# A change to a kernel

A Trainium2 kernel in raw Bass. Each change is traced through the code before it is run; then its result is given, and at the end why.

## The inputs

From the reference program:

~~~python
D_MODEL = 1024
BATCH = 1
SEQ = 256
DEPTH = 2
CHUNK = 64
Q_BLOCK = 128
ROPE_BASE = 10000.0
EPS = 1e-6
MLA_HEADS = 8
MLA_NOPE = 64
MLA_ROPE = 32
MLA_V = 64
MLA_Q_LORA = 256
MLA_KV_LORA = 128
FOX_HEADS = 8
FOX_DIM = 64
RET_HEADS = 4
RET_QK = 256
RET_V = 512
N_GROUPS = 4
EXPERTS_PER_GROUP = 8
N_EXPERTS = N_GROUPS * EXPERTS_PER_GROUP
TOP_K = 2
D_EXPERT = 512
MOE_BLOCK = 128
N_EVEN = (DEPTH + 1) // 2
N_ODD = DEPTH // 2
EVEN_IN = MLA_Q_LORA + MLA_KV_LORA + MLA_ROPE + 3 * FOX_HEADS * FOX_DIM + FOX_HEADS
EVEN_MIX = MLA_HEADS * MLA_V + FOX_HEADS * FOX_DIM
ODD_IN = 2 * RET_HEADS * RET_QK + 2 * RET_HEADS * RET_V
ODD_MIX = RET_HEADS * RET_V
kernel_name = 'hybrid_mla_fox_retention_hmoe'
_drawn_inputs = setup_inputs
def setup_inputs(seed: int = 0) -> dict:
    key = jax.random.key(seed)
    ks = jax.random.split(key, 24)
    nrm = lambda k, shape, fan_in: jax.random.normal(k, shape, jnp.float32) * (fan_in ** -0.5)
    gain = lambda k, shape: 1.0 + 0.02 * jax.random.normal(k, shape, jnp.float32)
    return {
        'x': jax.random.normal(ks[0], (BATCH, SEQ, D_MODEL), jnp.float32),
        'ln_mix_e': gain(ks[1], (N_EVEN, D_MODEL)),
        'w_in_e': nrm(ks[2], (N_EVEN, D_MODEL, EVEN_IN), D_MODEL),
        'ln_q_e': gain(ks[3], (N_EVEN, MLA_Q_LORA)),
        'w_uq_e': nrm(ks[4], (N_EVEN, MLA_Q_LORA, MLA_HEADS * (MLA_NOPE + MLA_ROPE)), MLA_Q_LORA),
        'ln_kv_e': gain(ks[5], (N_EVEN, MLA_KV_LORA)),
        'w_ukv_e': nrm(ks[6], (N_EVEN, MLA_KV_LORA, MLA_HEADS * (MLA_NOPE + MLA_V)), MLA_KV_LORA),
        'b_f_e': 3.0 + 0.5 * jax.random.normal(ks[7], (N_EVEN, FOX_HEADS), jnp.float32),
        'w_out_e': nrm(ks[8], (N_EVEN, EVEN_MIX, D_MODEL), EVEN_MIX),
        'ln_mix_o': gain(ks[9], (N_ODD, D_MODEL)),
        'w_in_o': nrm(ks[10], (N_ODD, D_MODEL, ODD_IN), D_MODEL),
        'w_out_o': nrm(ks[11], (N_ODD, ODD_MIX, D_MODEL), ODD_MIX),
        'ln_ffn': gain(ks[12], (DEPTH, D_MODEL)),
        'w_rg': nrm(ks[13], (DEPTH, D_MODEL, N_GROUPS), D_MODEL),
        'b_rg': 0.01 * jax.random.normal(ks[14], (DEPTH, N_GROUPS), jnp.float32),
        'w_re': nrm(ks[15], (DEPTH, D_MODEL, N_EXPERTS), D_MODEL),
        'b_re': 0.01 * jax.random.normal(ks[16], (DEPTH, N_EXPERTS), jnp.float32),
        'w_gate': nrm(ks[17], (DEPTH, N_EXPERTS, D_MODEL, D_EXPERT), D_MODEL),
        'w_up': nrm(ks[18], (DEPTH, N_EXPERTS, D_MODEL, D_EXPERT), D_MODEL),
        'w_down': nrm(ks[19], (DEPTH, N_EXPERTS, D_EXPERT, D_MODEL), D_EXPERT),
        'ln_f': gain(ks[20], (D_MODEL,)),
    }
def setup_inputs(seed=0):
    import zlib
    import numpy as np
    out = dict(_drawn_inputs(seed))
    spreads = {}
    factors = {'ln_q_e': 3.503, 'ln_f': 8.715, 'b_rg': 3.245, 'b_re': 3.544}
    for name, (base, spread) in spreads.items():
        noise = np.random.default_rng([zlib.crc32(name.encode()), seed]).standard_normal(out[name].shape)
        drawn = base * np.exp(spread * noise) if base else spread * noise
        out[name] = __import__('jax').numpy.asarray(drawn.astype(out[name].dtype))
    for name, factor in factors.items():
        out[name] = (out[name] * factor).astype(out[name].dtype)
    return out
~~~

## The kernel

This version passes the check below. Parts that the changes do not touch are left out, as marked.

~~~python
import concourse.bass as bass
from concourse import mybir
from contextlib import ExitStack
import numpy as np
F32 = mybir.dt.float32
F32R = mybir.dt.float32r
I32 = mybir.dt.int32
ACT = mybir.ActivationFunctionType
ALU = mybir.AluOpType
AX = mybir.AxisListType
P = 128
SEQ = 256
TC = SEQ // P
D = 1024
DC = D // P
# ... lines 16 to 18 left out
QK = NOPE + ROPE
# ... lines 20 to 23 left out
RH, RQK, RV = 4, 256, 512
GROUPS, PER, EXPERTS, DE = 4, 8, 32, 512
NR = GROUPS + EXPERTS
SLOTS = 32
ROUNDS = SEQ // SLOTS
RING = 11
UNIT = 4096
EVEN_UNITS, ODD_UNITS = 7, 16
BODY_UNITS = 3 * PER
# ... lines 33 to 47 left out
    def done(self, name):
        assert self.names[self.next] == name, (name, self.names[self.next])
        self.next += 1
        return 1
    def at(self, name):
        return self.names.index(name) + 1
# ... lines 54 to 87 left out
def build(nc, x_in, ln_mix_e, w_in_e, ln_q_e, w_uq_e, ln_kv_e, w_ukv_e, b_f_e, w_out_e,
# ... lines 89 to 91 left out
    with ctx:
        def sb(name, shape, dt=F32):
            return ctx.enter_context(nc.sbuf_tensor(name, shape, dt))
        def sem(name):
            return ctx.enter_context(nc.semaphore(name))
        base = (nc.sbuf_base + 31) // 32 * 32
        AT_A = RING * UNIT
        NA = 4696
        AT_XN = AT_A + NA
        AT_CONST = AT_XN + TC * D
        AT_SMALL = AT_CONST + 384
# ... lines 103 to 105 left out
        def at(floats, name, shape, dt=F32):
            return nc.alloc_sbuf_tensor_at(name, shape, dt, offset=base + 4 * floats)[tuple(slice(None) for _ in shape)]
        ring = at(0, "ring", [P, RING, UNIT])
        xn = at(AT_XN, "xn", [P, TC, D])
        const = at(AT_CONST, "const", [P, NFIXED])
        small = at(AT_SMALL, "small", [P, 1008])
        def C(name, rows=P):
# ... lines 113 to 148 left out
        gain_o = at(9 * UNIT + 2048, "gain_odd", [P, D])
        vr = at(9 * UNIT + 3072, "vr", [P, TC, RV])
        sg = at(10 * UNIT, "sg", [P, TC, RV])
        yr = at(10 * UNIT + 1024, "yr", [P, TC, RV])
        yh = at(10 * UNIT + 2048, "y_high", [P, TC, 4, P], F32R)
        yl = at(10 * UNIT + 3072, "y_low", [P, TC, 4, P], F32R)
        xg = at(AT_A, "xg", [P, DC, 4 * SLOTS])
        sel = at(AT_A + 1024, "sel", [P, TC, PER, SLOTS])
        gsel = at(AT_A + 1536, "gsel", [P, TC, PER, SLOTS])
        act_g = at(AT_A + 2048, "act_g", [P, P])
        hid = at(AT_A + 2176, "hid", [P, P])
        hidT = at(AT_A + 2304, "hidT", [P, 4, SLOTS])
        ye = at(AT_A + 2432, "ye", [P, D])
        gT = at(AT_A + 3456, "gT", [P, SEQ])
        asg = at(AT_A + 3712, "asg", [P, TC, GROUPS, PER])
        gates = at(AT_A + 3776, "gates", [P, TC, EXPERTS])
        place = at(AT_A + 3840, "place", [P, TC, EXPERTS])
# ... lines 166 to 171 stand in the diff
        ones = cut(1)
        all_ones = ones.broadcast_to([P, P])
# ... lines 174 to 179 left out
        std = cut(2)
        rstd = cut(2)
# ... lines 182 to 215 left out
        total = ctx.enter_context(nc.psum_tensor("total", [P, TC, D], F32))
        acc = [total[:, i // 2, (i % 2) * 512:(i % 2 + 1) * 512] for i in range(4)]
        wk = [ctx.enter_context(nc.psum_tensor(f"wk{i}", [P, 512], F32)) for i in range(4)]
# ... lines 219 to 222 left out
        gain_in = [sem(f"gain{b}_loaded") for b in range(2)]
# ... lines 224 to 228 left out
        moe_here = [[sem(f"moe{l}_slot{s}_loaded") for s in range(RING)] for l in range(2)]
# ... lines 230 to 235 left out
        act_s = sem("act_steps")
        dve_s = sem("dve_steps")
# ... lines 238 to 241 left out
        rounds_set = [sem(f"rounds{l}_set") for l in range(2)]
        stored = sem("out_stored")
# ... lines 244 to 250 stand in the diff
        odd_drained = [sem(f"odd_bank{b}_drained") for b in range(4)]
        O = {n: sem(f"o_{n}") for n in ("qT_done", "kT_done", "v_done", "sT_done", "sg_done", "y_done", "yT_done",
                                        "sq_done", "std_done",
                                        "ms_done", "rs_done", "ra_done", "yh_done", "out0", "out1")}
        def norm_steps(e):
            chunks = range(TC)
            transposed = [f"{e}:xT{i}" for i in range(4)]
            if e in ("ffn0", "ffn1"):
                return {"pe": transposed, "dve": [f"{e}:xa0", f"{e}:xn0", f"{e}:xa1", f"{e}:xn1", f"{e}:xT3", f"{e}:rs", f"{e}:lg"],
                        "act": [f"{e}:{s}" for s in ("sb0", "ms0", "sa0", "std0", "sb1", "ms1", "xT0", "xT1", "sa1", "xT2", "std1", "xs0", "xs1")]}
# ... lines 261 to 267 stand in the diff
            drains = [[f"{e}:xT{b}" for b in range(k, 4, 2)] for k in range(2)]
            return {"act": act + drains[0], "dve": dve + drains[1], "pe": transposed}
        N = {e: norm_steps(e) for e in ("mix0", "ffn0", "mix1", "ffn1", "fin")}
# ... lines 271 to 277 left out
        PE = Steps(N["mix0"]["pe"] + ["Z0", "Z1", "QF0", "CQ", "CK", "QF1", "QA0", "QB0", "QA1", "QB1",
# ... lines 279 to 286 left out
        A = Steps(N["mix0"]["act"] + ["exh0", "exh1", "Z0", "Z1", "sq4", "std4", "QF0", "CQ", "kpe", "zabs", "zexp", "zln",
                                      "QF1", "QA0", "QB0", "QA1", "QB1", "KN0", "KN2", "VM0", "QT0", "QT2"]
                  + att_act + N["ffn0"]["act"] + router_act(0) + N["mix1"]["act"] + N["ffn1"]["act"] + router_act(1)
                  + N["fin"]["act"])
# ... lines 291 to 296 left out
        V = Steps(N["mix0"]["dve"] + ["exl0", "exl1", "zlog", "ms4", "cqn", "kpe", "CK", "logf",
                                      "rope0", "rope1", "KN1", "KN3", "VM1", "KF0", "QT1", "QT3"] + att_dve
                  + N["ffn0"]["dve"] + router_dve(0) + N["mix1"]["dve"]
                  + N["ffn1"]["dve"] + router_dve(1) + N["fin"]["dve"])
# ... lines 301 to 320 left out
        MOE_UNITS = GROUPS * BODY_UNITS
# ... lines 322 to 350 left out
        def _(sp):
            x_v = x_in.rearrange("b (c p) d -> p (b c) d", p=P)
            for c in range(TC):
                sp.dma_start(x[:, c, :], x_v[:, c, :]).then_inc(x_in_sem[c], 16)
            sp.dma_start(gain_e[:, :], ln_mix_e[0:1, :].broadcast_to([P, D])).then_inc(first_gain_in, 16)
            sp.dma_start(const[:, :], consts[:, 0:NFIXED]).then_inc(const_in, 16)
            w = w_in_e[0].rearrange("(p c) n -> p c n", c=DC)
            sp.dma_start(z_w[:, :, 0:FQ], w[:, :, 0:FQ]).then_inc(even_here[0], 16)
            sp.dma_start(z_w[:, :, FQ:ZC], w[:, :, FQ + 3 * FW:]).then_inc(even_here[0], 16)
            def load_even(u):
                sp.dma_start(wide(1 + u), w[:, :, FQ + u * FW:FQ + (u + 1) * FW]).then_inc(even_here[1 + u], 16)
            load_even(0)
            sp.dma_start(uq_w, w_uq_e[0].rearrange("(c p) n -> p c n", p=P)).then_inc(even_here[4], 16)
            sp.dma_start(ukv_w, w_ukv_e[0]).then_inc(even_here[4], 16)
            load_even(1)
            load_even(2)
            sp.dma_start(masks[:, :], consts[:, NFIXED:]).then_inc(masks_in, 16)
            wo = w_out_e[0].rearrange("(u c p) n -> u p c n", u=2, c=4)
            sp.wait_ge(pe_s, PE.at("Z1"))
            sp.wait_ge(ready, 5)
            sp.dma_start(tall(EVEN_SLOT[6]), wo[1]).then_inc(even_here[6], 16)
            sp.wait_ge(pe_s, PE.at("QF1"))
            sp.dma_start(tall(EVEN_SLOT[5]), wo[0]).then_inc(even_here[5], 16)
            gate_v = w_gate.rearrange("l e (p c) n -> (l e) p (c n)", c=DC)
            up_v = w_up.rearrange("l e (p c) n -> (l e) p (c n)", c=DC)
# ... lines 376 to 383 stand in the diff
                    sp.wait_ge(moe_used[l], u + 1)
                    load_expert_part(l, u)
                sp.wait_ge(rounds_set[l], 1)
                n = sp.value_load(rounds[0:1, l:l + 1], min_val=1, max_val=ROUNDS)
                with sp.If(n > 1):
                    with sp.Fori(1, n) as r:
                        for u in range(MOE_UNITS):
                            before = u + 1 if u >= RING else unit_used(last_unit(l, moe_slot(l, u)))
                            sp.wait_ge(moe_used[l], r * MOE_UNITS + before)
# ... lines 393 to 395 left out
            for u in (0, 1, 2, 3, 4, 5, 6, 8, 7, 9, 10):
                sp.wait_ge(pe_s, PE.at(left_at[u]))
# ... lines 398 to 401 left out
            def load_odd(j):
# ... lines 403 to 409 left out
                elif kind == "wo":
                    sp.dma_start(tall(s), wo2[h]).then_inc(odd_here[s], 16)
                else:
                    first = 2 * RH * RQK + (RH * RV if kind == "g" else 0)
                    sp.dma_start(wide(s), wi[:, :, h * RV + first:(h + 1) * RV + first]).then_inc(odd_here[s], 16)
            def moe0_left(slot):
                sp.wait_ge(moe_used[0], n0 * MOE_UNITS + unit_used(last_unit(0, slot)))
            moe0_left(9)
            sp.dma_start(gain_o[:, :], ln_mix_o[0:1, :].broadcast_to([P, D])).then_inc(gain_in[0], 16)
            for j in range(4):
                moe0_left(odd_parts(j)[1])
                load_odd(j)
                if j == 0:
                    sp.dma_start(odd[:, :], consts_odd).then_inc(odd_in, 16)
# ... lines 424 to 426 left out
            for j in range(4, ODD_UNITS):
                sp.wait_ge(odd_used, 2 + j - 3)
                load_odd(j)
            for u, used in zip(range(3, RING - 1), (13, 14, 15, 15, 16, 16, 16)):
                sp.wait_ge(odd_used, 2 + used)
                load_expert_part(1, u)
            sp.wait_ge(dve_s, V.at("ffn1:xn1"))
            load_expert_part(1, RING - 1)
            n1 = rest_of_experts(1)
            sp.wait_ge(moe_used[1], n1 * MOE_UNITS + unit_used(last_unit(1, 9)))
            sp.dma_start(gain_o[:, :], ln_f[None, :].broadcast_to([P, D])).then_inc(gain_in[0], 16)
# ... lines 438 to 443 stand in the diff
        def _(pool):
            def bcast(ap, n):
# ... lines 446 to 449 left out
            stage_g = ring[:, 0, DC * ZC:DC * (ZC + 2 * GROUPS)].rearrange("p (l n) -> p l n", l=2)
            stage_e = ring[:, 0, DC * (ZC + 2 * GROUPS):DC * (ZC + 2 * NR)].rearrange("p (l n) -> p l n", l=2)
            pool.dma_start(br[:, 0, 0:GROUPS], bcast(b_rg[0:1, :], GROUPS)).then_inc(small_in, 16)
            pool.dma_start(br[:, 1, 0:GROUPS], bcast(b_rg[1:2, :], GROUPS)).then_inc(small_in, 16)
            pool.dma_start(br[:, 0, GROUPS:], bcast(b_re[0:1, :], EXPERTS)).then_inc(small_in, 16)
            pool.dma_start(br[:, 1, GROUPS:], bcast(b_re[1:2, :], EXPERTS)).then_inc(small_in, 16)
# ... lines 456 to 467 left out
            pool.wait_ge(dve_s, V.at("mix0:xn1"))
            pool.dma_start(gain_e[:, :], bcast(ln_ffn[0:1, :], D)).then_inc(gain_in[1], 16)
# ... lines 470 to 493 left out
            pool.wait_ge(dve_s, V.at("mix1:xn1"))
            pool.dma_start(gain_o[:, :], bcast(ln_ffn[1:2, :], D)).then_inc(gain_in[1], 16)
            gating(1)
        @block.tensor
        def _(pe):
            ident = C("ident")
            def every_eighth(v, k):
                return v.rearrange("p (a b) -> p b a", b=DC)[:, k, :]
            def transposed_norm(e):
                for c in range(TC):
                    pe.wait_ge(dve_s, V.at(f"{e}:xn{c}"))
# ... lines 505 to 513 left out
            def tok(c):
                return slice(c * P, (c + 1) * P)
            def split_project(dst, stat, mov, split=None, pieces=2, n=DC, first=True, last_one=True, passed=None):
                for k in range(n):
# ... lines 518 to 525 left out
                    last = nc.tensor.matmul(dst, sl, mh, start=False, stop=(k == n - 1 and last_one),
                                            skip_group_check=True)
# ... lines 528 to 554 left out
            def feature_major(u, m, bank):
                hi, lo = (shaped(part[s_], UNIT, DC) for s_ in even_parts(u))
                cols = slice(m * P, (m + 1) * P)
# ... lines 558 to 662 left out
            def even_out(u, c, hf, first, n):
                hi, lo = (shaped(part[s_], UNIT, 4) for s_ in even_parts(5 + u))
                cols = slice(hf * 512, (hf + 1) * 512)
# ... lines 666 to 672 left out
            def value_rows(c, quarters):
                hi, lo = (shaped(part[s_], UNIT, DC) for s_ in even_parts(3))
                for k in range(2 * quarters[0], 2 * quarters[-1] + 2):
                    if k % 2 == 0:
                        even_half(3)(k // 2)
                    for n, (st, mv) in enumerate(((exh, hi), (exh, lo), (exl, hi))):
                        last = nc.tensor.matmul(acc[2 if c == 0 else 0][:, :], st[:, k, tok(c)], mv[:, k, :],
                                                start=(k == 0 and n == 0), stop=(k == DC - 1 and n == 2),
                                                skip_group_check=True)
# ... lines 682 to 758 left out
            for k in range(1, 3):
                for c in range(TC):
                    for hf in range(2):
                        even_out(1, c, hf, k, 1)
# ... lines 763 to 765 left out
            def experts(l):
                m = M[l]
                e_ = f"ffn{l}"
                transposed_norm(e_)
                pe.wait_ge(ready, 5)
                for c in range(TC):
# ... lines 772 to 780 stand in the diff
                nc.tensor.matmul(wk[2][:, 0:32], all_ones, a_[0], start=True, stop=False)
                nc.tensor.matmul(wk[2][:, 0:32], all_ones, a_[1], start=False, stop=True).then_inc(pe_s, PE.done(f"ct{l}"))
# ... lines 783 to 785 left out
                keep_running(2)
                for n in ("y_ready", "combined"):
# ... lines 788 to 791 left out
                with pe.Fori(0, nr) as r:
                    for i in range(GROUPS):
                        it = r * GROUPS + i
# ... lines 795 to 809 stand in the diff
                            quad = e // 4
                            if e % 4 == 0:
                                pe.wait_ge(m["g_copied"], it * 2 + (quad + 1))
                                for half in range(2):
                                    b = wk[2 - half]
                                    for k in range(4):
                                        for c in range(TC):
                                            last = nc.tensor.matmul(
                                                b[:, k * P:(k + 1) * P], every_eighth(xn[:, c, :], 4 * half + k),
                                                sel[:, c, 4 * quad:4 * quad + 4, :].rearrange("p e s -> p (e s)"),
# ... lines 820 to 822 left out
                            def up_or_gate(part):
                                here(3 * e + part)
                                w_ = wide(moe_slot(l, i * BODY_UNITS + 3 * e + part))
                                for k in range(DC):
                                    if part == 0 and e % 4 == 0 and k % 4 == 0:
                                        pe.wait_ge(m[f"xg_copied{k // 4}"], it * 2 + (quad + 1))
# ... lines 829 to 834 left out
                            if e % 4 == 0:
                                pe.wait_ge(m["gsel_ready"], it + 1)
                                for c in range(TC):
                                    last = nc.tensor.matmul(
# ... lines 839 to 845 stand in the diff
                            pe.sem_inc(moe_used[l], 1)
                            here(3 * e + 2)
# ... lines 848 to 853 stand in the diff
                                                            start=(k == 0), stop=(k == 3))
# ... lines 855 to 861 stand in the diff
            pe.sem_inc(odd_used, 2)
            def fill(name, hp):
# ... lines 864 to 866 left out
            def parts(kind, hp):
                j = ODD_ORDER.index((kind, hp))
                hi, lo = (shaped(part[s_], UNIT, 4 if kind == "wo" else DC) for s_ in odd_parts(j))
# ... lines 870 to 874 left out
            def qk(hp, between=None):
                hi, lo, quarter = parts("qk", hp)
                for j, name in enumerate("qk"):
                    b, f = fill(name, hp)
                    for m_ in range(2):
                        if between and (j, m_) == (1, 1):
                            between(hp - 1)
                        cols = slice(j * RQK + m_ * P, j * RQK + (m_ + 1) * P)
# ... lines 883 to 913 left out
            def turn(hp):
# ... lines 915 to 920 left out
            def out_proj(hp):
                hi, lo, quarter = parts("wo", hp)
                for c in range(TC):
                    pe.wait_ge(O["yT_done"], (2 * hp + c + 1))
                    for hf in range(2):
                        cols = slice(hf * 512, (hf + 1) * 512)
# ... lines 927 to 946 left out
        def _(act):
# ... lines 948 to 953 left out
            def preload(function):
                k = warmed[0]
                warmed[0] += 1
                nc.scalar.activation(warm[:, 1 + k:2 + k], warm[:, 0:1], function)
            def root_mean(e, c, junk):
                src = x[:, c, :] if e == "mix0" else total[:, c, :]
# ... lines 960 to 966 left out
            def norm_stats(e, arrived):
                for c in range(TC):
                    arrived(c)
                    root_mean(e, c, xn[:, c, :])
                    root(e, c)
# ... lines 972 to 983 left out
            def high(u_slot, h_slot, n, first, done, pieces=2, which=None):
                for i in range(pieces) if which is None else (which,):
                    if i == 0:
                        first()
                    cols = slice(i * n // pieces, (i + 1) * n // pieces)
# ... lines 989 to 1001 left out
            norm_stats("mix0", lambda c: act.wait_ge(x_in_sem[c], 16))
# ... lines 1003 to 1045 left out
            for c in range(TC):
                for i, name in enumerate(("QA", "QB")):
                    act.wait_ge(pe_s, PE.at(f"{name}{c}"))
                    nc.scalar.activation(q_tok[:, c, i * 384:(i + 1) * 384], wk[banks[f"{name}{c}"]][:, 0:384], ACT.Copy,
                                         scale=QK ** -0.5).then_inc(act_s, A.done(f"{name}{c}"))
# ... lines 1051 to 1078 left out
            for a in range(16):
                if a == 3:
# ... lines 1081 to 1085 left out
                    nc.scalar.activation(vf[:, 0, :], acc[2], ACT.Copy).then_inc(act_s, A.done("VF0"))
# ... lines 1087 to 1096 left out
            def experts(l, arrived):
# ... lines 1098 to 1100 left out
                def upper_squares(c):
                    arrived(c)
                    if c:
                        act.wait_ge(act_s, A.at(f"{e_}:sa0"))
# ... lines 1105 to 1134 left out
                preload(ACT.Silu)
                act.wait_ge(rounds_set[l], 1)
                nr = act.value_load(rounds[0:1, l:l + 1], min_val=1, max_val=ROUNDS)
                with act.Fori(0, nr) as r:
                    for i in range(GROUPS):
                        it = r * GROUPS + i
                        for e in range(PER):
                            n_ = it * PER + e
                            if e % 4 == 0:
                                act.wait_ge(m["gath_ready"], it * 4 + (e // 2 + 1))
                                nc.scalar.activation(xg[:, 0:4, :],
                                                     wk[2][:, :].rearrange("p (c s) -> p c s", c=4), ACT.Copy
                                                     ).then_inc(m["xg_copied0"], 1)
                            act.wait_ge(m["gu_ready"], n_ + 1)
# ... lines 1149 to 1162 stand in the diff
                h_slot, s_ = odd_parts(j)
                def first():
                    here = sum(32 if ODD_ORDER[n][0] == "qk" else 16 for n in range(j % 4, j + 1, 4))
                    act.wait_ge(odd_here[s_], here)
                    if j < 2:
                        act.wait_ge(moe_used[0], nr0 * MOE_UNITS + unit_used(last_unit(0, h_slot)))
                    else:
                        act.wait_ge(odd_used, j + 1)
                high(s_, h_slot, UNIT, first, odd_high, 4)
            odd_high_of(0)
# ... lines 1173 to 1179 stand in the diff
                root_mean("mix1", c, yr[:, :, :].rearrange("p c n -> p (c n)"))
                act.wait_ge(act_s, A.at(f"mix1:sa{c}"))
            nc.scalar.activation(std, ss, ACT.Sqrt, scale=1.0 / D, bias=eps[:, 0:1]
                                 ).then_inc(act_s, A.done("mix1:std"))
            preload(ACT.Silu)
# ... lines 1185 to 1188 left out
            def values(hp):
                for c in range(TC):
                    b, d = got(f"v{c}", hp)
                    act.wait_ge(dve_s, V.at("mix1:rs"))
                    ins = nc.scalar.activation(vr[:, c, :], b[:, :], ACT.Copy, scale=row_r2[:, c:c + 1])
# ... lines 1194 to 1196 left out
            def gate(hp):
                for c in range(TC):
                    b, d = got(f"g{c}", hp)
                    nc.scalar.activation(sg[:, c, :], b[:, :], ACT.Silu, scale=row_r[:, c:c + 1]).then_inc(d, 1)
                    act.wait_ge(d, (odd_use(f"g{c}", hp)[1] + 2))
                    act.sem_inc(O["sg_done"], 1)
            def stats(hp):
# ... lines 1204 to 1208 left out
                nc.scalar.activation(std, ms, ACT.Sqrt).then_inc(O["std_done"], 1)
# ... lines 1210 to 1220 left out
            for h in range(RH):
# ... lines 1222 to 1224 left out
                if h < RH - 1:
                    odd_high_of(4 * h + 5)
                    odd_high_of(4 * h + 6)
                    values(h + 1)
                    odd_high_of(4 * h + 7)
# ... lines 1230 to 1237 stand in the diff
            def link(ins):
                links[0] += 1
                ins.then_inc(chain_v, 1)
                dve.wait_ge(chain_v, links[0])
            tt, ts, stt = nc.vector.tensor_tensor, nc.vector.tensor_scalar, nc.vector.scalar_tensor_tensor
            def norm(e, arrived, gain, gain_loaded, loads=1):
                for c in range(TC):
                    arrived(c)
                    dve.wait_ge(act_s, A.at(f"{e}:std{c}"))
# ... lines 1247 to 1262 stand in the diff
                    nc.vector.tensor_copy(xnT[:, 4:8, c * P:(c + 1) * P],
                                          wk[2 * c + 1][:, :].rearrange("p (k t) -> p k t", k=4)
                                          ).then_inc(dve_s, V.done(f"{e}:xT{2 * c + 1}"))
            def drain(dst, name, src):
                dve.wait_ge(pe_s, PE.at(name))
                nc.vector.tensor_copy(dst, src).then_inc(dve_s, V.done(name))
            def low(u_slot, h_slot, n, highs, done, pieces=2, which=None):
                for i in range(pieces) if which is None else (which,):
                    cols = slice(i * n // pieces, (i + 1) * n // pieces)
                    highs(i)
                    tt(part[u_slot][:, cols], ring[:, u_slot, cols], part[h_slot][:, cols].bitcast(F32), ALU.subtract
                       ).then_inc(done, 1)
            def even_low_of(u, pieces=2, which=None):
                h_slot, u_slot = even_parts(u)
                low(u_slot, h_slot, UNIT, lambda i: dve.wait_ge(even_high, split_before(u) + i + 1), even_low, pieces,
# ... lines 1278 to 1286 left out
            norm("mix0", lambda c: dve.wait_ge(x_in_sem[c], 16), gain_e, first_gain_in)
            drain_xT("mix0")
# ... lines 1289 to 1300 left out
            ts(lat[:, :, 1], lat[:, :, 1], 1.0 / KV_LORA, EPS, ALU.mult, ALU.add).then_inc(dve_s, V.done("ms4"))
# ... lines 1302 to 1331 left out
            stt(logf, zlog, 0.0, zabs, ALU.min, ALU.subtract).then_inc(dve_s, V.done("logf"))
# ... lines 1333 to 1343 left out
            drain(kfT[:, 0:2, :], "KF0", two(acc[0]))
# ... lines 1345 to 1403 left out
            def experts(l, arrived):
                m = M[l]
                e_ = f"ffn{l}"
                for c in range(TC):
                    arrived(c)
                    if c == 0:
                        dve.wait_ge(gain_in[1], 16 * (l + 1))
                    for hf, name in enumerate(("xa", "xn")):
                        if hf:
                            dve.wait_ge(act_s, A.at(f"{e_}:sb{c}"))
                        cols = slice(hf * 512, (hf + 1) * 512)
# ... lines 1415 to 1420 left out
                nc.vector.reciprocal(rstd, std).then_inc(dve_s, V.done(f"{e_}:rs"))
# ... lines 1422 to 1452 left out
                tt(asg, tmp, group_of(oh4), ALU.mult).then_inc(dve_s, V.done(f"asg{l}"))
# ... lines 1454 to 1458 left out
                nc.vector.reciprocal(p1, sg4).then_inc(dve_s, V.done(f"share{l}"))
# ... lines 1460 to 1463 left out
                ts(rounds[0:1, l:l + 1], more, 1.0, None, ALU.add).then_inc(rounds_set[l], 1)
# ... lines 1465 to 1478 left out
                with dve.Fori(0, nr) as r:
                    for i in range(GROUPS):
                        it = r * GROUPS + i
                        dve.wait_ge(m["sel_ready"], it + 1)
                        dve.wait_ge(pool_s, G.at(f"gates{l}"))
                        for c in range(TC):
                            gt = gates[:, c, i * PER:(i + 1) * PER][:, :, None].broadcast_to([P, PER, SLOTS])
                            ins = tt(gsel[:, c], sel[:, c], gt, ALU.mult)
                        ins.then_inc(m["gsel_ready"], 1)
                        for e in range(PER):
                            n_ = it * PER + e
                            if e % 4 == 0:
                                dve.wait_ge(m["gath_ready"], it * 4 + (e // 2 + 2))
# ... lines 1492 to 1497 stand in the diff
                            tt(hid.rearrange("p (c q) -> p q c", c=4), by4(wk[0][:, P:2 * P]), by4(act_g), ALU.mult
                               ).then_inc(m["hid_done"], 1)
                            dve.wait_ge(m["hid_done"], n_ + 2)
                            nc.vector.transpose(hidT.rearrange("p k s -> p (k s)"), hid).then_inc(m["hidT_ready"], 1)
                            if e % 4 == 0:
                                dve.wait_ge(m["g_ready"], it * 2 + (e // 4 + 1))
                                dve.wait_ge(m["combined"], it * 2 + (e // 4 + 1))
# ... lines 1505 to 1514 stand in the diff
                                       ).then_inc(m["place_moved"], 1)
                                    dve.wait_ge(m["place_moved"], r + 1)
                                choose((i + 1) % GROUPS)
                return lambda c: dve.wait_ge(m["combined0" if c == 0 else "combined"], nr * (GROUPS * 2) + c)
            summed = experts(0, lambda c: dve.wait_ge(pe_s, PE.at(f"OUT0:{c}")))
            def odd_low_of(j, which=None):
                h_slot, s_ = odd_parts(j)
                low(s_, h_slot, UNIT, lambda n: dve.wait_ge(odd_high, (4 * j + n + 1)), odd_low, 4, which)
            dve.wait_ge(gain_in[0], 16)
            for c in range(TC):
                summed(c)
                tt(xn[:, c, :], total[:, c, :], gain_o[:, :], ALU.mult).then_inc(dve_s, V.done(f"mix1:xn{c}"))
# ... lines 1527 to 1531 left out
            dve.wait_ge(act_s, A.at("mix1:std"))
            link(nc.vector.reciprocal(row_r, std))
            tt(row_r2, row_r, row_r, ALU.mult).then_inc(dve_s, V.done("mix1:rs"))
# ... lines 1535 to 1542 left out
            def rotate(hp):
                for j, (name, dst) in enumerate((("q", qT), ("k", kT))):
                    b, d = got(name, hp)
                    src = b[:, :].rearrange("p (m t) -> p m t", m=2)
                    tt(ra, src, cosT, ALU.mult).then_inc(O["ra_done"], 1)
                    tt(rb, src, sinT, ALU.mult).then_inc(d, 1)
# ... lines 1549 to 1554 left out
            def decay(hp):
                dec = odd[:, 512 + 384 * hp:512 + 384 * (hp + 1)]
                for s in range(2):
                    b, d = got(f"S{s}", hp)
                    w_ = SEQ - s * P
                    tt(sT[:, s * SEQ:s * SEQ + w_], b[:, 0:w_], dec[:, s * SEQ:s * SEQ + w_], ALU.mult).then_inc(d, 1)
                    dve.wait_ge(d, (odd_use(f"S{s}", hp)[1] + 2))
                    dve.sem_inc(O["sT_done"], 1)
            def finish(hp):
                dve.wait_ge(O["sq_done"], (2 * hp + 2))
                link(tt(ms, ss, row_r2, ALU.mult))
                ts(ms, ms, 1.0 / RV, EPS, ALU.mult, ALU.add).then_inc(O["ms_done"], 1)
                dve.wait_ge(O["std_done"], (hp + 1))
                link(nc.vector.reciprocal(rstd, std))
                tt(rstd, rstd, row_r, ALU.mult).then_inc(O["rs_done"], 1)
                dve.wait_ge(O["rs_done"], (hp + 1))
                for c in range(TC):
                    dve.wait_ge(O["sg_done"], (2 * hp + c + 1))
                    b, d = got(f"O{c}", hp)
                    stt(yr[:, c, :], b[:, :], rstd[:, c:c + 1], sg[:, c, :], ALU.mult, ALU.mult).then_inc(d, 1)
# ... lines 1575 to 1590 left out
            for h in range(RH):
# ... lines 1592 to 1594 left out
                if h < RH - 1:
                    rotate(h + 1)
                    odd_low_of(4 * h + 5)
                    odd_low_of(4 * h + 6)
                    decay(h + 1)
# ... lines 1600 to 1606 stand in the diff
    import concourse.bacc as _bacc
    from concourse.bass_utils import run_bass_kernel_spmd as _run
    nc = _bacc.Bacc("TRN2", target_bir_lowering=False, num_devices=1)
# ... lines 1610 to 1618 left out
~~~

## The check

Each version is built for the chip and then run in the instruction-level simulator with its race detector on. The run must end, and the outputs must be finite and agree with the reference within bounds. A version can fail by a data race, a semaphore race, a deadlock, NaN or inf, wrong values, a read of memory that it has not written, or a refusal by the build. The simulator fills memory that was never written with NaN and refuses most reads of bytes that still belong to an earlier tile. The race detector takes semaphore waits and drains, with what follows from them, as order. Queue order serves between TensorE's matmuls and transposes, except in the row-tile case below; on another engine it does not order a compute instruction's write after an earlier compute instruction's read, whatever the distance. It also counts as data races, when nothing orders them, two engines on one PSUM bank and 32-partition quadrant, reads included; two matmuls from different row tiles of one tiling mode into one bank and quadrant; and two Pool instructions in which different Q7 cores both read or both write the same 16 partitions, the cores being counted from each operand's start partition. A wait on an engine's compute instruction covers its earlier compute instructions. Most reads of SBUF or PSUM bytes last written under another tensor's name are refused, padding included.

## Change 1, to the kernel above

~~~diff
--- before.py
+++ after.py
@@ -166,6 +166,8 @@
         tmp = at(AT_A + 3904, "tmp", [P, TC, GROUPS, PER])
         best = at(AT_A + 3968, "best", [P, 2, TC, GROUPS, PER])
         rest = at(AT_A + 4096, "rest", [P, TC, GROUPS, PER])
+        y_last = at(AT_A + 4160, "y_last", [P, SEQ])
+        g_last = at(AT_A + 4416, "g_last", [P, SEQ])
         cut = Cut(small)
         wr = cut(2 * DC * NR, "p (l c n) -> p l c n", l=2, c=DC)
         br = cut(2 * NR, "p (l n) -> p l n", l=2)
@@ -244,7 +246,7 @@
         def moe_sems(l):
             names = ("sel_ready", "gath_ready", "xg_copied0", "xg_copied1", "gu_ready", "silu_done", "hid_done",
                      "hidT_ready", "y_ready", "y_copied", "g_ready", "g_copied", "combined0",
-                     "combined", "place_moved", "gsel_ready")
+                     "combined", "place_moved", "gsel_ready", "g_last_ready", "g_last_copied", "last_half_here", "last_half_combined")
             return {n: sem(f"m{l}_{n}") for n in names}
         M = [moe_sems(0), moe_sems(1)]
         odd_filled = [sem(f"odd_bank{b}_filled") for b in range(4)]
@@ -261,7 +263,7 @@
             act = sum([[f"{e}:sa{c}", f"{e}:std{c}"] for c in chunks], [])
             dve = [f"{e}:xn{c}" for c in chunks]
             if e == "fin":
-                return {"act": act, "dve": dve}
+                return {"act": act + ["fin:half1"], "dve": [f"fin:{s}" for s in ("u1", "u0", "r0", "xn0", "r1", "xn1")]}
             if e == "mix1":
                 return {"pe": transposed, "dve": [f"{e}:{s}" for s in ("xn0", "xn1", "xl0", "xl2", "xl1", "xl3", "rs")],
                         "act": [f"{e}:xh{b}" for b in range(4)] + [f"{e}:sa0", f"{e}:sa1", f"{e}:std"]}
@@ -376,8 +378,12 @@
             down_v = w_down.rearrange("l e (p c) n -> (l e) p (c n)", c=4)
             def load_expert_part(l, u):
                 s = moe_slot(l, u)
-                v = (gate_v, up_v, down_v)[u % 3]
-                sp.dma_start(ring[:, s, :], v[l * EXPERTS + u // 3]).then_inc(moe_here[l][s], 16)
+                v = (gate_v, up_v, down_v)[u % 3][l * EXPERTS + u // 3]
+                if u < MOE_UNITS - 1:
+                    sp.dma_start(ring[:, s, :], v).then_inc(moe_here[l][s], 16)
+                else:
+                    sp.dma_start(ring[:, s, 0:UNIT // 2], v[:, 0:UNIT // 2]).then_inc(moe_here[l][s], 16)
+                    sp.dma_start(ring[:, s, UNIT // 2:], v[:, UNIT // 2:]).then_inc(M[l]["last_half_here"], 16)
             def rest_of_experts(l):
                 sp.sem_inc(moe_used[l], RING)
                 for u in range(RING, MOE_UNITS):
@@ -438,6 +444,8 @@
             out_v = out.rearrange("b (c p) d -> p (b c) d", p=P)
             for c in range(TC):
                 sp.wait_ge(dve_s, V.at(f"fin:xn{c}"))
+                if c == 1:
+                    sp.wait_ge(act_s, A.at("fin:half1"))
                 sp.dma_start(out_v[:, c, :], x[:, c, :]).then_inc(stored, 16)
             sp.wait_ge(stored, 32)
         @block.gpsimd
@@ -772,9 +780,9 @@
                     normed(e_, c)
                     last = project(wk[0][:, c * 64:c * 64 + NR], lambda k: xnT[:, k, tok(c)], lambda k: wr[:, l, k, :])
                 last.then_inc(pe_s, PE.done(f"lg{l}"))
-                def keep_running(n):
+                def keep_running(n, b=wk[3]):
                     for _ in range(n):
-                        nc.tensor.matmul(wk[3][:, :], ident, small[:, 0:512], start=True, stop=True)
+                        nc.tensor.matmul(b[:, :], ident, small[:, 0:512], start=True, stop=True)
                 keep_running(3)
                 pe.wait_ge(dve_s, V.at(f"asg{l}"))
                 a_ = [asg[:, c, :, :].rearrange("p g j -> p (g j)") for c in range(TC)]
@@ -795,15 +803,39 @@
                         def here(idx):
                             u = i * BODY_UNITS + idx
                             pe.wait_ge(moe_here[l][moe_slot(l, u)], r * (16 * slot_loads(u)) + 16 * (u // RING + 1))
-                        def combine(quad):
-                            pe.wait_ge(m["y_copied"], (it * PER + 4 * quad) * 2 + 9)
+                        def combine(quad, experts_=4):
+                            pe.wait_ge(m["y_copied"], (it * PER + 4 * quad) * 2 + (1 + 2 * experts_))
                             pe.wait_ge(m["g_copied"], it * 2 + (quad + 2))
+                            rows = slice(0, 32 * experts_)
                             for c in range(TC):
                                 for hf in range(2):
-                                    last = nc.tensor.matmul(acc[2 * c + hf][:, :], gT[:, tok(c)],
-                                                            ye[:, hf * 512:(hf + 1) * 512],
+                                    last = nc.tensor.matmul(acc[2 * c + hf][:, :], gT[rows, tok(c)],
+                                                            ye[rows, hf * 512:(hf + 1) * 512],
                                                             start=False, stop=False, skip_group_check=True)
-                                last.then_inc(m["combined0" if c == 0 else "combined"], 1)
+                                if experts_ == 4:
+                                    last.then_inc(m["combined0" if c == 0 else "combined"], 1)
+                        def spread_last_gates():
+                            for c in range(TC):
+                                for j in range(4):
+                                    last = nc.tensor.matmul(wk[1][32 * j:32 * j + 32, tok(c)], gsel[:, c, PER - 1, :],
+                                                            ident, start=True, stop=True)
+                            last.then_inc(m["g_last_ready"], 1)
+                        def combine_last():
+                            pe.wait_ge(m["y_copied"], (it * PER + PER) * 2 + 1)
+                            pe.wait_ge(m["g_last_copied"], r + 1)
+                            for turn in range(2):
+                                if turn:
+                                    pe.wait_ge(m["last_half_combined"], r * 4 + 4)
+                                for c in range(TC):
+                                    for j in ((c + turn) % 2, (c + turn) % 2 + 2):
+                                        rows = slice(32 * j, 32 * j + 32)
+                                        last = nc.tensor.matmul(
+                                            acc[2 * c + j // 2][:, (j % 2) * 256:(j % 2 + 1) * 256], g_last[rows, tok(c)],
+                                            y_last[rows, :], start=False, stop=False, skip_group_check=True)
+                                        if turn == 0:
+                                            last.then_inc(m["last_half_combined"], 1)
+                                    if turn:
+                                        last.then_inc(m["combined0" if c == 0 else "combined"], 1)
                         pe.wait_ge(m["sel_ready"], it + 1)
                         for e in range(PER):
                             n_ = it * PER + e
@@ -839,7 +871,13 @@
                                         wk[1][:, tok(c)], gsel[:, c, e:e + 4, :].rearrange("p e s -> p (e s)"),
                                         ident, start=True, stop=True)
                                 last.then_inc(m["g_ready"], 1)
+                            final = i == GROUPS - 1 and e == PER - 1
+                            if final:
+                                spread_last_gates()
+                                combine(1, 3)
                             up_or_gate(1).then_inc(m["gu_ready"], 1)
+                            if final:
+                                keep_running(1, wk[2])
                             if e == 4:
                                 combine(0)
                             pe.wait_ge(m["hidT_ready"], n_ + 1)
@@ -848,6 +886,9 @@
                             pe.wait_ge(m["y_copied"], n_ * 2 + 1)
                             wd = tall(moe_slot(l, i * BODY_UNITS + 3 * e + 2))
                             for k in range(4):
+                                if final and k == 2:
+                                    keep_running(1, wk[2])
+                                    pe.wait_ge(m["last_half_here"], r * 16 + 16)
                                 for j in range(4):
                                     last = nc.tensor.matmul(wk[3][32 * j:32 * j + 32, 0:256], hidT[:, k, :],
                                                             wd[:, k, j * 256:(j + 1) * 256],
@@ -855,7 +896,7 @@
                             last.then_inc(m["y_ready"], 1)
                             pe.wait_ge(m["y_ready"], n_ + 2)
                             pe.sem_inc(moe_used[l], 1)
-                        combine(1)
+                        combine(1) if i < GROUPS - 1 else combine_last()
             experts(0)
             transposed_norm("mix1")
             pe.wait_ge(dve_s, V.at("mix1:xl2"))
@@ -1149,14 +1190,21 @@
                             act.wait_ge(m["hid_done"], n_ + 1)
                             nc.scalar.activation(act_g, wk[0][:, 0:P], ACT.Silu
                                                  ).then_inc(m["silu_done"], 1)
+                            final = i == GROUPS - 1 and e == PER - 1
+                            if final:
+                                preload(ACT.Sqrt)
                             act.wait_ge(m["y_ready"], n_ + 2)
                             if e % 4 == 0:
                                 act.wait_ge(m["combined"], it * 2 + (e // 4 + 1))
                             q = slice(32 * (e % 4), 32 * (e % 4) + 32)
-                            for j in range(2):
-                                last = nc.scalar.activation(ye[q, j * 256:(j + 1) * 256],
-                                                            wk[3][32 * j:32 * j + 32, 0:256], ACT.Copy)
-                            last.then_inc(m["y_copied"], 1)
+                            if final:
+                                nc.scalar.activation(y_last[0:64, :], wk[3][0:64, 0:256], ACT.Copy
+                                                     ).then_inc(m["y_copied"], 1)
+                            else:
+                                for j in range(2):
+                                    last = nc.scalar.activation(ye[q, j * 256:(j + 1) * 256],
+                                                                wk[3][32 * j:32 * j + 32, 0:256], ACT.Copy)
+                                last.then_inc(m["y_copied"], 1)
                 return nr, lambda c: act.wait_ge(m["combined0" if c == 0 else "combined"], nr * (GROUPS * 2) + c)
             nr0, summed = experts(0, lambda c: act.wait_ge(pe_s, PE.at(f"OUT0:{c}")))
             def odd_high_of(j):
@@ -1173,7 +1221,6 @@
             for b in range(4):
                 act.sem_inc(odd_drained[b], 1)
             high_xT("mix1")
-            preload(ACT.Sqrt)
             act.wait_ge(dve_s, V.at("mix1:xn1"))
             summed(1)
             for c in range(TC):
@@ -1230,8 +1277,14 @@
                     stats(h + 1)
                     gate(h + 1)
             _, summed = experts(1, lambda c: act.wait_ge(O[f"out{c}"], RH))
-            preload(ACT.Sqrt)
-            norm_stats("fin", summed)
+            def arrived(c):
+                summed(c)
+                if c:
+                    act.wait_ge(dve_s, V.at("fin:u1"))
+            norm_stats("fin", arrived)
+            act.wait_ge(dve_s, V.at("fin:r1"))
+            nc.scalar.activation(x[:, 1, 512:], x[:, 1, 512:], ACT.Copy, scale=rstd[:, 1:2]
+                                 ).then_inc(act_s, A.done("fin:half1"))
         @block.vector
         def _(dve):
             links = [0]
@@ -1247,16 +1300,8 @@
                     link(nc.vector.reciprocal(rstd[:, c:c + 1], std[:, c:c + 1]))
                     if c == 0:
                         dve.wait_ge(gain_loaded, 16 * loads)
-                    if e == "fin":
-                        for hf in range(2):
-                            cols = slice(hf * 512, (hf + 1) * 512)
-                            last = stt(x[:, c, cols], total[:, c, cols], rstd[:, c:c + 1], gain[:, cols],
-                                       ALU.mult, ALU.mult)
-                        last.then_inc(dve_s, V.done(f"{e}:xn{c}"))
-                    else:
-                        src = x[:, c, :] if e == "mix0" else total[:, c, :]
-                        stt(xn[:, c, :], src, rstd[:, c:c + 1], gain[:, :],
-                            ALU.mult, ALU.mult).then_inc(dve_s, V.done(f"{e}:xn{c}"))
+                    stt(xn[:, c, :], x[:, c, :], rstd[:, c:c + 1], gain[:, :],
+                        ALU.mult, ALU.mult).then_inc(dve_s, V.done(f"{e}:xn{c}"))
             def drain_xT(e):
                 for c in range(TC):
                     dve.wait_ge(pe_s, PE.at(f"{e}:xT{2 * c + 1}"))
@@ -1492,6 +1537,10 @@
                                 nc.vector.tensor_copy(xg[:, 4:8, :],
                                                       wk[1][:, :].rearrange("p (c s) -> p c s", c=4)
                                                       ).then_inc(m["xg_copied1"], 1)
+                            final = i == GROUPS - 1 and e == PER - 1
+                            if final:
+                                dve.wait_ge(m["g_last_ready"], r + 1)
+                                nc.vector.tensor_copy(g_last, wk[1][:, 0:SEQ]).then_inc(m["g_last_copied"], 1)
                             dve.wait_ge(m["silu_done"], n_ + 1)
                             dve.wait_ge(m["y_ready"], n_ + 1)
                             by4 = lambda a: a.rearrange("p (q c) -> p q c", c=4)
@@ -1505,10 +1554,13 @@
                                 nc.vector.tensor_copy(gT, wk[1][:, 0:SEQ]).then_inc(m["g_copied"], 1)
                             dve.wait_ge(m["y_ready"], n_ + 2)
                             q = slice(32 * (e % 4), 32 * (e % 4) + 32)
-                            for j in range(2, 4):
-                                last = nc.vector.tensor_copy(ye[q, j * 256:(j + 1) * 256],
-                                                             wk[3][32 * j:32 * j + 32, 0:256])
-                            last.then_inc(m["y_copied"], 1)
+                            if final:
+                                nc.vector.tensor_copy(y_last[64:P, :], wk[3][64:P, 0:256]).then_inc(m["y_copied"], 1)
+                            else:
+                                for j in range(2, 4):
+                                    last = nc.vector.tensor_copy(ye[q, j * 256:(j + 1) * 256],
+                                                                 wk[3][32 * j:32 * j + 32, 0:256])
+                                last.then_inc(m["y_copied"], 1)
                             if e == 5:
                                 if i == GROUPS - 1:
                                     ts(place[:, :, :], place[:, :, :], float(SLOTS), None, ALU.subtract
@@ -1600,7 +1652,20 @@
                     odd_low_of(4 * h + 7)
                     finish(h + 1)
             summed = experts(1, lambda c: dve.wait_ge(O[f"out{c}"], RH))
-            norm("fin", summed, gain_o, gain_in[0], 2)
+            dve.wait_ge(gain_in[0], 32)
+            for c in (1, 0):
+                if c:
+                    summed(1)
+                else:
+                    dve.wait_ge(act_s, A.at("fin:sa0"))
+                tt(x[:, c, :], total[:, c, :], gain_o[:, :], ALU.mult).then_inc(dve_s, V.done(f"fin:u{c}"))
+            for c in range(TC):
+                dve.wait_ge(act_s, A.at(f"fin:std{c}"))
+                nc.vector.reciprocal(rstd[:, c:c + 1], std[:, c:c + 1]).then_inc(dve_s, V.done(f"fin:r{c}"))
+                dve.wait_ge(dve_s, V.at(f"fin:r{c}"))
+                cols = slice(0, 1024 if c == 0 else 512)
+                ts(x[:, c, cols], x[:, c, cols], rstd[:, c:c + 1], None, ALU.mult
+                   ).then_inc(dve_s, V.done(f"fin:xn{c}"))
 _INS = ['x', 'ln_mix_e', 'w_in_e', 'ln_q_e', 'w_uq_e', 'ln_kv_e', 'w_ukv_e', 'b_f_e', 'w_out_e', 'ln_mix_o', 'w_in_o',
         'w_out_o', 'ln_ffn', 'w_rg', 'b_rg', 'w_re', 'b_re', 'w_gate', 'w_up', 'w_down', 'ln_f']
 def kernel(**inputs):
~~~

### Trace

1. Hunks in order.
 - New SBUF names `y_last` and `g_last`, [128,256] each, at AT_A+4160 and AT_A+4416.
 - Four new semaphores per layer.
 - New "fin" step lists.
 - The load of unit 95 is split over `moe_here` and `last_half_here`.
 - The final store gains a wait on `fin:half1`.
 - `keep_running` takes a bank.
 - PE: `combine(quad, experts_)`, `spread_last_gates` (wk[1]), `combine_last` (acc banks), the k==2 wait, and keep-alive matmuls on wk[2].
 - ACT: `preload(ACT.Sqrt)` moves into the loop, the final `y_last` copy is added, and the fin tail changes.
 - DVE: `norm` is reduced, the `g_last` and `y_last` copies are added, and the fin tail is rewritten.

2. Space. `g_last` ends at 4416+256 = 4672, and `NA = 4696`. `rest` starts at 4096 with 2*4*8 = 64 floats and ends at 4160. There is no overlap with the printed expert buffers. Other phases' names in AT_A are left out, so their overlap with 4160..4672 cannot be traced.

3. Who writes the new names first? `g_last` is copied whole from `wk[1][:, 0:SEQ]`. `y_last` is written on rows 0:64 by ACT and 64:128 by DVE, 256 columns each. `combine_last` waits for `y_copied` and `g_last_copied` before reading either. All bytes carry the right name by then.

4. Split load. `tall` gives four chunks of 1024 floats, so the first 2048 floats are k=0,1. `here(23)` at i=3 is unit 95, and its `moe_here` increment of 16 now comes with the first half only. At k==2 PE waits `last_half_here` at r*16+16: 16 in round 0, 32 in round 1. Each DMA in flight has its own semaphore. The next load into that slot follows `moe_used`, which PE raises after waiting for y_ready. The counts agree.

5. Does `spread_last_gates` overwrite wk[1] while DVE still reads it? At e=7 the last DVE reads are the xg and gT copies of e=4. PE waited `hidT_ready` for e=5 and e=6, and those DVE instructions come after the gT copy. They cover it. Each matmul writes 32 partitions by 128 columns with K=128, and `start=True` in the second c clears only bits, not the finished columns of the first. `gsel` is rewritten in the next round only after DVE waited `g_last_ready`.

6. `combine(1, 3)` waits y_copied at (8it+4)*2+7 = 16it+15. With one initial increment (the line is left out, but `n_ * 2 + 1` implies it), after e=6 the count is 1+2*(8it+7) = 16it+15. `g_copied` must reach 2it+3, which the quad-1 gT copy gives. Rows 0:96 hold e=4,5,6. The e=7 block is not read. That closes exactly.

7. Does `combine_last` place the values correctly? The down projection leaves output columns 256j.. on partitions 32j... of wk[3]. `y_last` keeps the partitions. `acc[2*c + j//2]`, columns (j%2)*256, is output column 256j of chunk c. `g_last` repeats the same 32 gates on each quadrant. K=32 operands both start at 32j, which the Trainium skill (TensorE page) lists as 0/32/64/96 for the row position.

8. Row-tile conflict: can two row tiles meet in one bank? Turn 0, c=0: j=0 to acc0, j=2 to acc1. c=1: j=1 to acc2, j=3 to acc3. These are four distinct banks. Turn 1 puts j=1 on acc0, j=3 on acc1, j=0 on acc2, j=2 on acc3, each a different row tile from turn 0. Before it stands `last_half_combined` at r*4+4, and turn 0 gives four increments per round, so all four writes are complete. The K=96 matmuls before are of another tiling mode, and queue order serves. From round r to r+1, turn 0 follows `combined` → ACT's wait at e=0 → `y_copied` → PE's wait. The PSUM page's warning on different row tiles in one bank is met by that wait.

9. Counts of `combined`. In the last group `combine(1,3)` gives none and `combine_last` gives one per c in turn 1. The total stays 8 per round. `summed` waits nr*8 and nr*8+1, as before. The c=0 increment rides on j=3, issued after j=1, so both c=0 banks are complete.

10. Keep-alive matmuls on wk[2]. Its only loop reader, the xg copy on ACT, was waited for by `xg_copied0`. The one inside the k loop sits in another bank than the open wk[3] groups, so their bits survive. No fault there.

11. Final copies. ACT reads wk[3] partitions 0:64 and DVE 64:128: same bank, different quadrants. One increment each keeps `y_copied` at two per expert. In the next round the writers of `y_last`, `g_last` and `ye` have waited `combined`, which includes `combine_last`.

12. Cyclic wait? DVE at e=7 waits g_last_ready. PE reaches the spread after gate, needing nothing of DVE's e=7. `combine(1,3)` needs e=6 copies, done earlier in both queues. No cycle.

13. `preload(ACT.Sqrt)`: two calls removed, one added per layer, so the count of `warm` columns is equal. Repeated rounds rewrite one column with PE round trips between. The ScalarE page says a back-end pass loads tables before each activation needing one, so Silu in round 2 is served.

14. Fin. DVE order u1,u0,r0,xn0,r1,xn1 matches the step list; ACT adds half1 last. PSUM: ACT squares total[:,0] while DVE reads total[:,1]. DVE u0 waits `fin:sa0`, and ACT's c=1 waits `fin:u1`. Both bank pairs are handed over in order.

15. Same-engine read after write, which the VectorE page says DRAIN does not protect: xn0 reads x from u0 and rstd from r0, and the wait on r0 covers both. r1 covers u1 for xn1. ACT waits r1 before reading x[:,1,512:] and rstd. DVE then writes only columns 0:512. SP waits xn1 and half1 before storing c=1. The gain wait of 32 covers both loads of `gain_o` that count on `gain_in[0]`. Gain then rstd is the same product.

16. `norm` now reads x only. The remaining printed call is "mix0", whose source was x already.

17. Forecast. The riskiest access is turn 1 of `combine_last`, closed by `pe.wait_ge(m["last_half_combined"], r * 4 + 4)`. What remains open is the unseen overlay at AT_A+4160 and builder acceptance of row position 96. No printed line shows a fault, so the version is expected to pass.

Verdict before the run: it passes the check (chance of passing: 84 in 100).

### Result

The version passed the check.

## Why change 1 passed

A near version failed with a data race:

~~~text
PsumBankConflict: PSUM bank conflict (core 0): Activation READ(total) and the earlier DVE READ(total) both use PSUM bank 0, partitions 0-31, and nothing orders them: the earlier instruction is DVE instruction #706 and engine Activation is only synchronized with DVE instructions through #705.
Prior Instruction I-13517 : DVE TensorTensor wait:S[m1_combined0]>=R[DVE_tmp_13514] out=[dt.float32@x_69_set:[[2048, 128], [1, 1024]]] in=[dt.float32@total_set:[[2048, 128], [1, 1024]], dt.float32@gain_odd_90_set:[[1024, 128], [1, 1024]]] op=AluOpType.mult  update:S[dve_steps]++1
[cut]
~~~

From that version to this one:

~~~diff
--- before.py
+++ after.py
@@ -264,5 +264,5 @@
             dve = [f"{e}:xn{c}" for c in chunks]
             if e == "fin":
-                return {"act": act + ["fin:half1"], "dve": [f"fin:{s}" for s in ("u0", "u1", "r0", "xn0", "r1", "xn1")]}
+                return {"act": act + ["fin:half1"], "dve": [f"fin:{s}" for s in ("u1", "u0", "r0", "xn0", "r1", "xn1")]}
             if e == "mix1":
                 return {"pe": transposed, "dve": [f"{e}:{s}" for s in ("xn0", "xn1", "xl0", "xl2", "xl1", "xl3", "rs")],
@@ -1278,5 +1278,9 @@
                     gate(h + 1)
             _, summed = experts(1, lambda c: act.wait_ge(O[f"out{c}"], RH))
-            norm_stats("fin", summed)
+            def arrived(c):
+                summed(c)
+                if c:
+                    act.wait_ge(dve_s, V.at("fin:u1"))
+            norm_stats("fin", arrived)
             act.wait_ge(dve_s, V.at("fin:r1"))
             nc.scalar.activation(x[:, 1, 512:], x[:, 1, 512:], ACT.Copy, scale=rstd[:, 1:2]
@@ -1650,6 +1654,9 @@
             summed = experts(1, lambda c: dve.wait_ge(O[f"out{c}"], RH))
             dve.wait_ge(gain_in[0], 32)
-            for c in range(TC):
-                summed(c)
+            for c in (1, 0):
+                if c:
+                    summed(1)
+                else:
+                    dve.wait_ge(act_s, A.at("fin:sa0"))
                 tt(x[:, c, :], total[:, c, :], gain_o[:, :], ALU.mult).then_inc(dve_s, V.done(f"fin:u{c}"))
             for c in range(TC):
~~~

The place most easily broken is the fin tail, where `total` is read by two engines. ACT squares `total[:, c, :]` and DVE multiplies `total[:, c, :]` by `gain_o`. Each chunk c fills two PSUM banks, and the check counts two engines on one bank and quadrant as a race, reads included; the PSUM page says the same of the chip.

In the passing version DVE takes c=1 first while ACT squares c=0. DVE's u0 then stands behind `dve.wait_ge(act_s, A.at("fin:sa0"))`, and ACT's c=1 pass behind `act.wait_ge(dve_s, V.at("fin:u1"))`. Each chunk thus passes from one engine to the other by a semaphore.

The near version ran `for c in range(TC)` with only `summed(c)` on DVE, and `norm_stats("fin", summed)` on ACT. Both engines were released by the same `combined0` count. The message shows exactly this: the DVE TensorTensor waits on `m1_combined0`, reads `total` and `gain_odd`, writes x, and meets an Activation read of `total` in bank 0, partitions 0-31, ordered only through DVE #705.

The other new risk, different row tiles in one accumulation bank, is kept apart by `pe.wait_ge(m["last_half_combined"], r * 4 + 4)`; its removal is not run.

The trace in hindsight. The forecast was right. Step 14 decided it: it named the ACT and DVE reads of `total` and both waits that hand the banks over, the pair in the near version's message. Step 8 closed the row-tile risk, with four increments per round against r*4+4. Recounted: 16it+15 for `y_copied`, 4672 under 4696, 16 and 32 for `last_half_here`, 8 for `combined`. Step 2 left the overlay on AT_A+4160 open and step 16 of the trace spoke only of printed lines; steps 6 and 13 rested partly on left-out lines, the initial `y_copied` increment and other uses of `warm`. The pass settles the overlay and row position 96 for the build and simulator, not for the chip. Step 17 ranked the row-tile wait as riskiest, ahead of the fin hand-over.

To carry over. When a change lets VectorE read a PSUM result straight away instead of after ScalarE's statistics on it, check every bank that both engines read for a semaphore between the two reads, since read against read on one bank and quadrant also collides.
